# A change to a kernel

A Trainium2 kernel in raw Bass. Each change is traced through the code before it is run; then its result is given, and at the end why.

## The inputs

From the reference program:

~~~python
D_MODEL = 1024
BATCH = 1
SEQ = 128
DEPTH = 2
DEC_BATCH = 1
DEC_SEQ = 1024
PAST_LEN = 128
GRID_W = 64
N_MIXERS = 3
N_SC = len(range(0, DEPTH, N_MIXERS))
N_MLA = len(range(1, DEPTH, N_MIXERS))
N_HY = len(range(2, DEPTH, N_MIXERS))
D_FF = 4 * D_MODEL
MOD_CHUNKS = 6
EPS = 1e-6
N_HEADS = 16
QK_NOPE = 64
ROPE_DIM = 32
AXIS_ROPE = ROPE_DIM // 2
QK_DIM = QK_NOPE + ROPE_DIM
V_DIM = 64
Q_RANK = 384
KV_RANK = 256
ROPE_THETA = 10000.0
Q_BLOCK = 128
HY_EMB = 33
HY_BANDS = (HY_EMB - 1) // 2
HY_ORDER = 64
HY_TARGET = 1e-2
HY_FAST = 0.3
HY_SLOW = 1.5
kernel_name = 'hybrid_conv_mla_hyena_diffusion_step'
F32 = jnp.float32
~~~

The reference program's inputs, by name, type and shape:

~~~text
x_prompt: float32 [1, 128, 1024]
x_sample: float32 [1, 1024, 1024]
cache_ckv: float32 [1, 1, 128, 256]
cache_kpe: float32 [1, 1, 128, 32]
c: float32 [1, 1024]
c_ctx: float32 [1024]
norm1_g: float32 [2, 1024]
norm2_g: float32 [2, 1024]
mod_w: float32 [2, 1024, 6144]
mod_b: float32 [2, 6144]
mlp_w1: float32 [2, 1024, 4096]
mlp_w2: float32 [2, 4096, 1024]
sc_w_in: float32 [1, 1024, 3072]
sc_conv_w: float32 [1, 3, 1024]
sc_conv_b: float32 [1, 1024]
sc_w_out: float32 [1, 1024, 1024]
mla_w_dq: float32 [1, 1024, 384]
mla_q_norm_g: float32 [1, 384]
mla_w_uq: float32 [1, 384, 1536]
mla_w_dkv: float32 [1, 1024, 288]
mla_kv_norm_g: float32 [1, 256]
mla_w_ukv: float32 [1, 256, 2048]
mla_qn_g: float32 [1, 96]
mla_kn_g: float32 [1, 96]
mla_w_o: float32 [1, 1024, 1024]
hy_w_in: float32 [0, 1024, 3072]
hy_conv_w: float32 [0, 3, 3072]
hy_conv_b: float32 [0, 3072]
hy_f_w0: float32 [0, 33, 64]
hy_f_b0: float32 [0, 64]
hy_f_w1: float32 [0, 64, 64]
hy_f_b1: float32 [0, 64]
hy_f_w2: float32 [0, 64, 64]
hy_f_b2: float32 [0, 64]
hy_f_w3: float32 [0, 64, 2048]
hy_sin_freq: float32 [0, 64]
hy_bias: float32 [0, 1024]
hy_w_out: float32 [0, 1024, 1024]
~~~

## The kernel

This version passes the check below. Parts that the changes do not touch are left out, as marked.

~~~python
from contextlib import ExitStack
import concourse.bass as bass
from concourse import mybir
from concourse.alu_op_type import AluOpType as ALU
ACT = mybir.ActivationFunctionType
AX_X = mybir.AxisListType.X
F32 = mybir.dt.float32
F32R = mybir.dt.float32r
ds = bass.ds
P = 128
D = 1024
KT = D // P
NS, NP = 1024, 128
N = NS + NP
NT = N // P
TB = 384
BANK = 512
# ... lines 18 to 20 left out
MODS = 6 * KT
# ... lines 22 to 24 left out
HEADS, NOPE, ROPE, QK, VD = 16, 64, 32, 96, 64
QR, KVR = 384, 256
QT, CT = QR // P, KVR // P
KEYS = N + 128
KTILES = KEYS // P
PROMPT_K, CACHE_K = 8, 9
# ... lines 31 to 47 left out
SKEW = 2
QUERY_UNITS = 5
ROWS_FREE = 5
# ... lines 51 to 56 stand in the diff
MLP_BLOCKS = CHUNKS * BLOCKS_CHUNK
B_IN = 0
B_OUT = B_IN + BLOCKS_IN
B_MLP0 = B_OUT + BLOCKS_OUT
B_LAT = B_MLP0 + MLP_BLOCKS
B_ATT = B_LAT + QT + CT + 1
B_WO = B_ATT + 2 * PAIRS
B_MLP1 = B_WO + BLOCKS_OUT
B_END = B_MLP1 + MLP_BLOCKS
VEC = {}
# ... lines 67 to 69 left out
    VEC[_name] = (_row, _row + _rows)
    _row += _rows
VROWS = _row
def block_words(b):
    if B_ATT <= b < B_WO:
        return QT * 2 * QK + CT * 2 * NOPE if (b - B_ATT) % 2 == 0 else CT * 2 * VD
# ... lines 76 to 78 left out
def block_stages(b):
    if B_ATT <= b < B_WO:
        return 0
    for start in (B_MLP0, B_MLP1):
# ... lines 83 to 89 stand in the diff
U_V, U_TURN, U_QK, U_MAX = 3, 6, 8, 1
U_PAIR = U_V + U_TURN + U_QK + U_MAX + U_TURN + U_MAX
U_LEAD = U_QK + U_TURN + U_MAX
def attention_released(b):
    p, odd = divmod(b - B_ATT, 2)
# ... lines 95 to 99 left out
        self.at, self.step, self.i = dict(at), {}, None
# ... lines 101 to 115 left out
def build(nc, T, outs):
    y_t, new_ckv, new_kpe = outs
    with ExitStack() as ctx:
# ... lines 119 to 139 left out
        trig = at("trig", [P, 2, NT, ROPE], F32, cursor[0] - 2 * D * 4)
        kpe_rot = at("kpe_rot", [P, KTILES, ROPE], F32, cursor[0] - 2 * D * 4 + 2 * NT * ROPE * 4)
        sums = at("sums", [P, N], F32, cursor[0] - N * 4)
# ... lines 143 to 148 left out
        rstd = new("rstd", [P, N])
        rot_cos, rot_sin, rot_a, rot_b = (
            at(f"rot{k}", [P, NT, ROPE], F32, cursor[0] - N * 4 + k * NT * ROPE * 4) for k in range(4))
        kpe = new("kpe", [P, KTILES, ROPE])
        kpe_sq = new("kpe_sq", [P, KTILES])
        g_q = new("g_q", [P, QK])
        g_k = new("g_k", [P, QK])
# ... lines 156 to 165 left out
        ql = at("ql", [P, QT, N], F32, G0)
        ckv = at("ckv", [P, CT, KEYS], F32, G0 + QT * N * 4)
# ... lines 168 to 173 left out
        ql_hi = at("ql_hi", [P, QT, N], F32R, H0)
        ql_lo = at("ql_lo", [P, QT, N], F32R, H0 + QT * N * 4)
        ckv_hi = at("ckv_hi", [P, CT, KEYS], F32R, H0 + 2 * QT * N * 4)
        ckv_lo = at("ckv_lo", [P, CT, KEYS], F32R, H0 + 2 * QT * N * 4 + CT * KEYS * 4)
# ... lines 178 to 193 left out
        p32, p_lo, p_hi = [], [], []
# ... lines 195 to 198 left out
        junk = new("junk", [P, KTILES * ROPE])
# ... lines 200 to 203 left out
        ps = nc.alloc_psum_tensor("ps", [P, 8 * BANK], F32)
        def bank(k, n=BANK):
# ... lines 206 to 217 left out
        def norm_tile(t):
            return ps[:, 6 * BANK + t % 8 * P:6 * BANK + (t % 8 + 1) * P]
# ... lines 220 to 241 left out
        mod_done = sem("mod_done")
# ... lines 243 to 245 left out
        stage_done = sem("stage_done")
        stage_free = sem("stage_free")
# ... lines 248 to 251 left out
        turn_out = sem("turn_out")
# ... lines 253 to 260 left out
        t_done = sem("t_done")
        h_hi_done = sem("h_hi_done")
        h_lo_done = sem("h_lo_done")
        h_free = sem("h_free")
        norm_mm = sem("norm_mm")
        norm_half = sem("norm_half")
        norm_ready = sem("norm_ready")
        hid_squared = sem("hid_squared")
        lat_done = sem("lat_done")
# ... lines 270 to 275 left out
        x_spilled = sem("x_spilled")
        x_back = sem("x_back")
        cache_loaded = sem("cache_loaded")
        new_stored = sem("new_stored")
# ... lines 280 to 302 left out
        def _(sp):
# ... lines 304 to 312 left out
            def load_mod(index):
# ... lines 314 to 316 left out
                if L.i is not None or L.at["m"] >= FIRST_MODS + 2:
                    sp.wait_ge(mod_done, L.count("m", 1))
# ... lines 319 to 349 left out
            sp.dma_start(kpe[:, CACHE_K, :], T["cache_kpe"][0, 0]).then_inc(gains_in, 16)
            sp.dma_start(g_q[:, :], T["mla_qn_g"].to_broadcast([P, QK])).then_inc(gains_in, 16)
            sp.dma_start(g_k[:, :], T["mla_kn_g"].to_broadcast([P, QK])).then_inc(gains_in, 16)
# ... lines 353 to 372 left out
            if LAYERS > 1:
                load(B_LAT)
                load(B_LAT + 1)
                sp.wait_ge(mod_done, 2 * MODS)
                sp.dma_start(trig[:, :, :, :], T["trig"]).then_inc(gains_in, 16)
                sp.wait_ge(stage_done, stages_through(B_LAT - 1))
                sp.dma_start(ckv[:, :, N:KEYS], T["cache_t"]).then_inc(cache_loaded, 16)
# ... lines 380 to 396 left out
            for j in range(KT):
                sp.wait_ge(stage_free, STAGES - KT + j + 1)
# ... lines 399 to 401 left out
        def _(pool):
# ... lines 403 to 405 left out
            pool.memset(ones[:, P // 2:P], 1.0).then_inc(stage_free, 1)
            pool.memset(eps[:, :], EPS).then_inc(stage_free, 1)
# ... lines 408 to 444 left out
            split_pairs(B_LAT // 2)
            if LAYERS > 1:
                split_pairs((B_ATT - B_LAT) // 2)
# ... lines 448 to 454 stand in the diff
                                            (qT_lo[0][QK:QROWS, :], 0.0, p_free),
                                            (qT_lo[1][QK:QROWS, :], 0.0, arena_ready),
                                            (kT_lo[0][QK:QROWS, :], 0.0, o_free), (kT_lo[1][QK:QROWS, :], 0.0, o_free),
# ... lines 458 to 463 left out
                split_lo(block_words(B_ATT))
# ... lines 465 to 482 left out
        def _(act):
# ... lines 484 to 486 left out
            def split_hi(words=WSLOT):
# ... lines 488 to 492 left out
                elif L.i is not None or b >= 2:
                    act.wait_ge(stage_done, L.count("b", 2, stages_through))
                act.activation(w_hi[s][:, 0:words], w_raw[s][:, 0:words], ACT.Copy).then_inc(w_hi_done, 1)
                L.at["b"] += 1
            def square(src, t, width):
                if L.i is not None or L.at["acc"] >= 2:
                    act.wait_ge(acc_done, L.count("acc", 1))
                act.activation(tmp[t][:, 0:N], src, ACT.Square, scale=width ** -0.5).then_inc(sq_done, 1)
                L.at["acc"] += 1
            def rms(out):
                C["rms"] += 1
                act.wait_ge(mean_mm, C["rms"])
                act.activation(root[:, :], mean_ps(L.at["s"]), ACT.Sqrt, bias=eps[:, 0:1]).then_inc(mean_root, 1)
                act.wait_ge(stage_done, L.at["s"] - 1)
                act.activation(cols3(out[:, :]), stage_ps(L.at["s"]), ACT.Copy).then_inc(stage_free, 1)
                L.at["s"] += 1
            def first_norm():
                for j in range(KT):
                    act.wait_ge(t_done, C["t"] + 1)
# ... lines 512 to 517 left out
                for a, z, c in SEGS:
                    ins = act.activation(h_hi[:, j, a:z], x[:, j, a:z], ACT.Identity, scale=gain[:, n, j, c:c + 1])
                ins.then_inc(h_hi_done, 1)
# ... lines 521 to 535 stand in the diff
            def out_blocks(n):
                with act.Fori(0, KT // 2 - 1) as i:
                    L.enter(i, b=2, s=2, acc=2)
# ... lines 539 to 547 left out
                for j in range(KT - 1):
                    act.wait_ge(h_free, C["free"] + j + 1)
# ... lines 550 to 556 left out
            def relu_of_stage():
                act.wait_ge(stage_done, L.count("s", 1))
                act.activation(cols3(tmp[0][:, 0:N]), stage_ps(L.at["s"]), ACT.Relu).then_inc(relu_done, 1)
                L.at["s"] += 1
                act.wait_ge(stage_free, L.count("s"))
            def relu_of_product(k):
                L.at["s"] += 1
                act.wait_ge(stage_free, L.count("s"))
# ... lines 565 to 571 left out
            def whole_high(n, j):
                act.wait_ge(t_done, C["t"] + 1)
# ... lines 574 to 578 left out
            def chunk(split_last=True, first=None, before_norm=None):
                for k in range(2 * HT):
                    if k < HT:
# ... lines 582 to 587 left out
                        act.activation(hid_hi[:, k, :], tmp[1][:, 0:N], ACT.Copy).then_inc(hid_hi_done, 1)
# ... lines 589 to 618 left out
            for j in range(KT):
                if j == 2:
                    act.wait_ge(row_mm, 1)
                    act.activation(cond_row[:, :, :].rearrange("p c n -> p (c n)"), ps[:, 0:2 * D],
                                   ACT.Copy).then_inc(row_out, 1)
# ... lines 624 to 628 left out
            act.wait_ge(mod_done, FIRST_MODS)
            first_norm()
            def in_blocks(last=False):
                for k in range(6):
                    if k % 3 == 0:
                        act.wait_ge(stage_done, L.count("s", 1))
                        act.wait_ge(stage_free, L.count("s"))
                        act.activation(cols3(tmp[0][:, 0:N]), stage_ps(L.at["s"]), ACT.Copy).then_inc(stage_free, 1)
# ... lines 637 to 644 left out
            act.wait_ge(stage_free, L.at["s"] - 3)
            for j in range(KT):
                if j < KT - 1:
                    act.wait_ge(h_free, j + 1)
                else:
                    split_hi()
                    act.wait_ge(stage_free, L.at["s"])
                act.activation(h_hi[:, j, 0:N], v32[:, j, :], ACT.Copy).then_inc(h_hi_done, 1)
# ... lines 653 to 695 stand in the diff
                    A.at["u"] += 1
                def v_unit(k, i):
                    a, z = groups(KTILES, 4)[i]
                    b0 = unit_ps(k)
                    unit_high(v_cols(v_hi, a, z), ps[:, b0:b0 + (z - a) * 2 * VD].rearrange(
                        "p (t h n) -> p t h n", h=2, n=VD))
                def turn_queries(k, s, i):
                    a, z = groups(NT, 4)[i]
# ... lines 704 to 718 left out
                def expanded(k, out, n, shape):
                    b0 = unit_ps(k)
                    rows_ = ps[:, b0:b0 + n]
                    act.wait_ge(unit_done, A.count("u", -1))
                    act.activation(out, shape(rows_), ACT.Copy)
                    act.activation(rows_, rows_, ACT.Square).then_inc(unit_sq, 1)
                    A.at["u"] += 1
                def q_unit(k, i):
                    a, z = groups(NT, 2)[i]
                    expanded(k, q_tok[:, a:z, :, :].rearrange("p t h n -> p (t h n)"), (z - a) * 2 * QK, lambda v: v)
                def k_unit(k, i):
# ... lines 730 to 740 stand in the diff
                        turn_queries(2 * i + 1, 1, i)
                def expand_and_turn(k):
                    for i in range(3):
                        q_unit(k + 2 * i, i)
                        turn_keys(k + 2 * i + 1, 1, i)
                    for i in (3, 4):
                        q_unit(k + 3 + i, i)
# ... lines 748 to 753 left out
                def step(head, j):
# ... lines 755 to 759 left out
                    act.activation(p32[s][:, 0:n], bank(3 + pos % 2, n), ACT.Exp, scale=SCALE).then_inc(p_exp, 1)
                    act.wait_ge(p_exp, A.count("j", -1))
                    act.activation(p_hi[s][:, 0:n], p32[s][:, 0:n], ACT.Copy).then_inc(p_hi_done, 1)
                    A.at["j"] += 1
                def output(head, qb, p):
# ... lines 765 to 773 left out
                    act.activation(sums[to, cols], pv_ps(g, of, n), ACT.Copy).then_inc(o_free, 1)
                def pair(last, p):
                    for pos in range(2 * STEPS):
# ... lines 777 to 794 left out
                        if j == SPLIT_AT and not last:
                            split_hi(block_words(B_ATT + 1) if head == 0 else WSLOT)
                        if pos in (14, STEPS + 9 + LAG):
                            output(head, 0, p)
                        if pos in (STEPS + 6, STEPS + 7):
                            output(0, pos - STEPS - 5, p)
                    output(1, 1, p)
# ... lines 802 to 808 stand in the diff
                split_hi(block_words(B_ATT))
                A.at["u"] += U_MAX
                with act.Fori(0, PAIRS - 1) as p:
# ... lines 812 to 821 left out
        def _(pe):
# ... lines 823 to 836 left out
            def stage(w0, tiles, src, ready=None, free=None, wide=False):
                s, slot = L.at["s"], L.at["b"] % 2
                pe.wait_ge(stage_free, L.count("s", 1))
                for k in range(tiles):
# ... lines 841 to 846 left out
                    if free and k < tiles - 1:
                        ins.then_inc(free, 1)
                ins.then_inc(stage_done, 1)
# ... lines 850 to 852 left out
            def skewed_blocks(ready, wide=False):
                for k in range(KT + SKEW):
# ... lines 855 to 860 left out
                    for n in range(2):
# ... lines 862 to 865 left out
                        if t == 0:
                            weights(n)
                            pe.wait_ge(stage_free, L.count("s", 1 - n))
                        if n == 0:
                            ready(t)
                        ins = three(token_tiles(s, wide), t, t == 0, t == KT - 1,
                                    [w_hi[slot][:, t * P:(t + 1) * P], w_lo[slot][:, t * P:(t + 1) * P]],
                                    [lambda c, h=h: h[:, t, tile_cols(c, wide)] for h in (h_hi, h_lo)])
                        if t == KT - 1:
# ... lines 875 to 882 stand in the diff
                                    start=True, stop=True)
                ins.then_inc(mean_mm, 1)
                C["rms"] += 1
            def norm_broadcast():
                pe.wait_ge(mean_inverse, C["rms"])
                for t in range(NT - 1):
                    ins = pe.matmul(norm_tile(t), root[:, t:t + 1].to_broadcast([P, P]), ident[:, :],
                                    start=True, stop=True)
                ins.then_inc(norm_mm, 1)
            def norm_last():
                C["norm"] += 1
                pe.wait_ge(norm_half, C["norm"])
                pe.matmul(norm_tile(NT - 1), root[:, NT - 1:NT].to_broadcast([P, P]), ident[:, :],
                          start=True, stop=True).then_inc(norm_mm, 1)
            def h_block(ready=None, free=None, wide=False):
                weights()
                stage(lambda k: k * P, KT, (h_hi, h_lo), ready, free, wide)
                L.at["b"] += 1
            def h_ready(base):
                return lambda k: pe.wait_ge(h_lo_done, base + k + 1)
# ... lines 903 to 908 left out
            def cond_rows():
                for c in range(2):
                    for k in range(KT):
                        ins = pe.matmul(ps[:, c * D + k * P:c * D + (k + 1) * P],
# ... lines 913 to 919 stand in the diff
                    ins = pe.transpose(ps[:, b * BANK + k * P:b * BANK + k * P + rows_], src, ident[0:rows_, 0:rows_])
                ins.then_inc(turn_mm, 1)
                C["turn"] += 1
            def sum_squares(n):
                s = L.at["s"]
                C["acc"] += n
                pe.wait_ge(acc_done, C["acc"])
                pe.wait_ge(stage_free, max(s - 1, 2))
                for t in range(NT):
                    ins = pe.matmul(mean_ps(s)[:, t:t + 1], tmp[2][:, t * P:(t + 1) * P], ones[:, 0:1],
                                    start=True, stop=True)
                ins.then_inc(mean_mm, 1)
                C["rms"] += 1
                pe.wait_ge(mean_inverse, C["rms"])
                for t in range(NT):
                    ins = pe.matmul(stage_ps(s)[:, t // 3, t % 3 * P:(t % 3 + 1) * P],
                                    root[:, t:t + 1].to_broadcast([P, P]), ident[:, :], start=True, stop=True)
                ins.then_inc(stage_done, 1)
                L.at["s"] += 1
            def first_down_block():
                weights()
                slot = L.at["b"] % 2
                for half, t in DOWN_ORDER:
                    if t == 0:
                        pe.wait_ge(stage_free, L.count("s", 1 - half))
# ... lines 945 to 951 left out
                    if t == HT - 1:
                        ins.then_inc(stage_done, 1)
# ... lines 954 to 970 left out
            def mlp():
                chunk(h_ready(C["h"]))
                C["h"] += 2 * KT
                pe.wait_ge(h_lo_done, C["h"])
# ... lines 975 to 1000 left out
            def out_blocks():
                skewed_blocks(h_ready(C["h"]))
                with pe.Fori(1, KT // 2 - 1) as i:
                    L.enter(i - 1, b=2, s=2)
                    for k in range(2):
                        h_block()
                    L.leave(KT // 2 - 2)
                h_block()
                h_block(free=h_free)
                C["h"] += KT
# ... lines 1011 to 1033 stand in the diff
                        pe.wait_ge(unit_free, A.count("u", back))
                    return unit_ps(k)
                def unit_end(ins):
                    ins.then_inc(unit_done, 1)
                    A.at["u"] += 1
                def q_unit(k, i):
                    if i == 0:
                        weights()
                    a, z = groups(NT, 2)[i]
                    b0 = unit(k)
                    for t in range(a, z):
                        out = ps[:, b0 + (t - a) * 2 * QK:b0 + (t - a + 1) * 2 * QK]
                        for kt in range(QT):
                            cols = slice(kt * 2 * QK, (kt + 1) * 2 * QK)
                            ins = three([(out, 0)], kt, kt == 0, kt == QT - 1,
# ... lines 1049 to 1057 stand in the diff
                    b0 = unit(k)
                    for t in range(a, z):
                        out = ps[:, b0 + (t - a) * 2 * VD:b0 + (t - a + 1) * 2 * VD].rearrange(
                            "p (h n) -> p h n", h=2)
                        for kt in range(CT):
                            ins = three([(out, 0)], kt, kt == 0, kt == CT - 1,
                                        [r[:, kt, t * P:(t + 1) * P] for r in (ckv_hi, ckv_lo)],
                                        [lambda _, w=w: w[:, w0:w0 + 2 * CT * VD].rearrange(
                                            "p (h k n) -> p h k n", h=2, k=CT)[:, :, kt, :]
# ... lines 1067 to 1148 left out
                def pair(last):
# ... lines 1150 to 1175 left out
                                turn_part(k, pos == TURN_K)
                            if pos == ROWS_A:
                                max_unit(k + U_TURN)
# ... lines 1179 to 1185 stand in the diff
                turn_part(U_QK, True)
                for t in range(NT):
                    max_tile(0, t, t % 2 * 5 * BANK, min(t, 1))
# ... lines 1189 to 1202 left out
        def _(dve):
# ... lines 1204 to 1206 left out
            def own(ins):
                ins.then_inc(dve_self, 1)
                S.at["n"] += 1
                dve.wait_ge(dve_self, S.count("n"))
            def shifts_out():
                dve.wait_ge(mod_mm, KT)
                dve.tensor_tensor(mod[:, 0:KT, :], shift_ps.rearrange("p (k c) -> p k c", c=2),
                                  mod_bias[:, 0:KT].unsqueeze(2).to_broadcast([P, KT, 2]), ALU.add).then_inc(mod_done, KT)
                L.at["m"] += KT
            def first_gain(k):
# ... lines 1217 to 1223 left out
                dve.tensor_scalar(gain[:, 0, k, :], mod_acc[:, slot, :], scale_bias[:, k:k + 1],
                                  vec[:, g0 + k:g0 + k + 1], ALU.add, ALU.mult).then_inc(mod_done, 1)
                L.at["m"] += 1
                dve.wait_ge(mod_done, L.at["m"])
            def first_norm():
                def scaled(k):
                    if C["h"]:
                        dve.wait_ge(h_lo_done, C["h"])
# ... lines 1232 to 1234 left out
                    ins.then_inc(t_done, 1)
# ... lines 1236 to 1242 left out
                dve.wait_ge(stage_free, L.at["s"])
                scaled(0)
                shifts_out()
                for k in range(KT):
# ... lines 1247 to 1249 left out
                    dve.wait_ge(t_done, C["t"] - (1 if k + 1 < KT else 0))
# ... lines 1251 to 1255 left out
                    ins.then_inc(h_lo_done, 1)
            def mod_next(index):
# ... lines 1258 to 1260 left out
                for c, product in enumerate((mod_prod, raw)):
                    ins = dve.tensor_tensor_reduce(product, raw, cond_row[:, c, :], 1.0, 0.0, ALU.mult, ALU.add,
                                                   mod_acc[:, slot, c:c + 1])
                own(ins)
                dve.tensor_scalar(mod[:, ds(index, 1), :].rearrange("p a c -> p (a c)"), mod_acc[:, slot, :],
# ... lines 1266 to 1272 stand in the diff
                C["turn"] += 1
            def no_squares():
                own(dve.memset(tmp[2][:, 0:N], 0.0))
            def add_square(t):
                if L.i is not None or L.at["acc"] >= 1:
                    dve.wait_ge(acc_done, L.count("acc"))
                dve.wait_ge(sq_done, L.count("acc", -1))
                dve.tensor_tensor(tmp[2][:, 0:N], tmp[2][:, 0:N], tmp[t][:, 0:N], ALU.add).then_inc(acc_done, 1)
                L.at["acc"] += 1
            def inverse_root(whole=True):
                C["rms"] += 1
                dve.wait_ge(mean_root, C["rms"])
                dve.reciprocal(root[:, :], root[:, :]).then_inc(mean_inverse, 1)
                L.at["s"] += 1
                if whole:
                    dve.wait_ge(stage_free, L.at["s"])
            def norm_gain(n):
                scale = n // 2 * MODS + (3 * (n % 2) + 1) * KT
                dve.wait_ge(mod_done, scale + KT)
# ... lines 1292 to 1301 left out
            def low_tile(n, j):
# ... lines 1303 to 1307 left out
                ins.then_inc(h_lo_done, 1)
            def norm_inverse():
                C["rms"] += 1
                dve.wait_ge(mean_root, C["rms"])
                dve.reciprocal(root[:, :], root[:, :]).then_inc(mean_inverse, 1)
                C["norm"] += 1
            def low_rows(dst, src, hi, first, end):
                n = src.shape[2]
                for j in range(first, end):
                    C["h"] += 1
                    dve.wait_ge(h_hi_done, C["h"])
                    dve.tensor_tensor(dst[:, j, 0:n], src[:, j, :], hi[:, j, 0:n].bitcast(F32),
                                      ALU.subtract).then_inc(h_lo_done, 1)
            def residual(j, gate):
                dve.wait_ge(stage_done, L.count("s", 1))
                dve.wait_ge(stage_free, L.count("s"))
# ... lines 1324 to 1327 left out
                ins.then_inc(stage_free, 1)
# ... lines 1329 to 1358 left out
            def whole_row(n, j):
                dve.wait_ge(h_lo_done, C["h"])
# ... lines 1361 to 1363 left out
                ins.then_inc(t_done, 1)
                C["t"] += 1
            def whole_low(n, j, behind):
                C["h"] += 1
                dve.wait_ge(t_done, C["t"] - behind)
# ... lines 1369 to 1373 left out
                ins.then_inc(h_lo_done, 1)
# ... lines 1375 to 1381 left out
            def square_of_product(k):
                dve.wait_ge(stage_done, L.count("s", 1))
                dve.wait_ge(norm_ready, C["norm"])
                dve.wait_ge(hid_squared, C["first"] + k)
                dve.tensor_copy(row_shift[:, k % 2, :], shift_row(L.at["s"]))
                dve.tensor_tensor(cols3(tmp[0][:, 0:N]), stage_ps(L.at["s"]), cols3(rstd[:, :]),
                                  ALU.mult).then_inc(stage_free, 1)
                L.at["s"] += 1
            def square_of_stage(k):
                dve.wait_ge(relu_done, L.count("hid", -1))
                if k == 0:
                    dve.wait_ge(stage_free, L.count("s"))
                else:
                    dve.wait_ge(hid_lo_done, L.count("hid"))
                dve.scalar_tensor_tensor(cols3(tmp[1][:, 0:N]), stage_ps(L.at["s"]), 0.0,
                                         cols3(tmp[0][:, 0:N]), ALU.max, ALU.mult).then_inc(stage_free, 1)
                L.at["s"] += 1
                dve.wait_ge(stage_free, L.count("s"))
            def chunk(gate, m0, first=None, before_norm=None):
                for k in range(2 * HT):
# ... lines 1402 to 1413 left out
                    else:
                        for half in range(2):
                            j = (k - HT) * 2 + half
                            if first is not None:
                                dve.wait_ge(t_done, C["t"])
# ... lines 1419 to 1438 left out
            def mlp(layer, mods):
                gate = layer * MODS + 5 * KT
                dve.wait_ge(h_lo_done, C["h"])
# ... lines 1442 to 1468 left out
            dve.wait_ge(h_lo_done, C["h"])
# ... lines 1470 to 1474 left out
            def in_group(i, f, last=False):
                mod_next(i * 6 + (FIRST_MODS + 3 * f))
                L.at["s"] += 1
                dve.wait_ge(stage_done, L.count("s", 1))
                dve.wait_ge(stage_free, L.count("s"))
# ... lines 1480 to 1483 left out
                ins.then_inc(stage_free, 1)
                L.at["s"] += 1
                mod_next(i * 6 + (FIRST_MODS + 3 * f + 1))
                dve.wait_ge(stage_free, L.count("s"))
# ... lines 1488 to 1495 left out
                dve.wait_ge(stage_done, L.count("s", 1))
# ... lines 1497 to 1501 left out
                ins.then_inc(stage_free, 1)
# ... lines 1503 to 1516 left out
            if LAYERS > 1:
                dve.wait_ge(norm_ready, C["norm"])
                def latent_out(j, dst):
                    dve.wait_ge(stage_done, L.at["s"] - 1)
                    if j >= 2:
                        dve.wait_ge(lat_done, j - 1)
                    dve.tensor_copy(row_shift[:, j % 2, :], shift_row(L.at["s"]))
                    dve.tensor_tensor(cols3(dst), stage_ps(L.at["s"]), cols3(rstd[:, :]), ALU.mult).then_inc(stage_free, 1)
                    L.at["s"] += 1
                def sum_latent(n):
                    no_squares()
# ... lines 1528 to 1558 stand in the diff
                for s in range(2):
                    ins = dve.tensor_tensor(halves(rot_sin[:, :, :])[:, :, :, s, :], halves(trig[:, 1, :, :])[:, :, :, s, :],
# ... lines 1561 to 1581 stand in the diff
                    A.at["u"] += 1
                def unit_low(out, in_, hi):
                    A.at["hi"] += 1
                    dve.wait_ge(unit_hi, A.count("hi"))
                    unit_out(dve.tensor_tensor(out, in_, hi.bitcast(F32), ALU.subtract))
                A.at["hi"] = A.at["sq"] = A.at["rot"] = 0
                def v_unit(k, i):
                    a, z = groups(KTILES, 4)[i]
# ... lines 1590 to 1596 left out
                def turn_keys(k, s, i):
# ... lines 1598 to 1600 left out
                    dve.wait_ge(unit_hi, A.count("hi"))
# ... lines 1602 to 1609 left out
                def unit_sums(k, first, rows_, n):
# ... lines 1611 to 1613 left out
                    unit_out(dve.tensor_reduce(ssq[:, first:first + rows_],
                                               ps[:, b0:b0 + rows_ * n].rearrange("p (r n) -> p r n", n=n), AX_X, ALU.add))
                def q_unit(k, i):
                    a, z = groups(NT, 2)[i]
                    unit_sums(k, 2 * a, 2 * (z - a), QK)
                def k_units(k):
                    for i, (a, z) in enumerate(groups(KTILES, 4)):
                        unit_sums(k + i, 2 * NT + 2 * a, 2 * (z - a), NOPE)
                    dve.wait_ge(unit_free, A.count("u"))
# ... lines 1623 to 1631 stand in the diff
                        v_unit(2 * i, i)
                        turn_queries(2 * i + 1, 1, i)
                def expand_and_turn(k, before):
                    for i in range(3):
                        q_unit(k + 2 * i, i)
                        turn_keys(k + 2 * i + 1, 1, i)
                    for i in (3, 4):
                        q_unit(k + 3 + i, i)
                        if i == 3 and before is not None:
# ... lines 1641 to 1669 left out
                def max_out(t, first=0):
                    n = NP if t == NT - 1 else NS + P
                    dve.wait_ge(max_mm, A.count("m", -1))
                    dve.tensor_reduce(row_max[:, t:t + 1], ps[:, first:first + n], AX_X, ALU.max).then_inc(max_free, 1)
# ... lines 1674 to 1693 left out
                def pair(first, last, p, before):
# ... lines 1695 to 1711 left out
                    if not last:
                        turn_units(U_V + U_TURN + U_QK + U_MAX, 0)
                        for t in range(NT):
                            max_out(t)
                        max_rows(U_V + U_TURN + U_QK + U_MAX + U_TURN, 0)
                        for piece in range(2):
# ... lines 1718 to 1727 stand in the diff
                pair(True, False, 0, None)
                with dve.Fori(1, PAIRS - 1) as p:
                    A.enter(p - 1, u=U_PAIR, g=6, m=2 * NT, r=1, hi=U_V + 2 * U_TURN, sq=U_QK, rot=1)
# ... lines 1731 to 1752 left out
def groups(n, size):
    return [(a, min(a + size, n)) for a in range(0, n, size)]
def halves(ap):
    return ap.rearrange("p t (a s d) -> p t a s d", a=2, s=2)
def v_cols(t, a, z):
    return t[:, a:z, :].rearrange("p t (g n) -> p t g n", g=3)[:, :, 0:3:2, :]
def constants():
# ... lines 1760 to 1763 left out
    trig = np.zeros((P, 2, NT, ROPE), np.float32)
# ... lines 1765 to 1806 left out
_OUTS = [((P, KT, N), "float32"), ((P, CT, NP), "float32"), ((1, 1, NP, ROPE), "float32")]
def kernel(**inputs):
# ... lines 1809 to 1819 left out
    for i, (shape, dtype) in enumerate(_OUTS):
        outs.append(nc.dram_tensor(f"out_{i}_dram", shape, mybir.dt.from_np(_np.dtype(dtype)), kind="ExternalOutput").ap())
    build(nc, tensors, outs)
    r = _run(nc, [arrays], core_ids=[0])
    y, ckv, kpe = (r.results[0][f"out_{i}_dram"] for i in range(len(_OUTS)))
    y = _np.ascontiguousarray(y.transpose(2, 1, 0)).reshape(N, D)
    ckv = _np.ascontiguousarray(ckv.transpose(2, 1, 0)).reshape(1, 1, NP, KVR)
    return y[None, NS:], y[None, :NS], ckv, kpe
~~~

## The check

Each version is built for the chip and then run in the instruction-level simulator with its race detector on. The run must end, and the outputs must be finite and agree with the reference within bounds. A version can fail by a data race, a semaphore race, a deadlock, NaN or inf, wrong values, a read of memory that it has not written, or a refusal by the build. The simulator fills memory that was never written with NaN and refuses most reads of bytes that still belong to an earlier tile.

## Change 1, to the kernel above

~~~diff
--- before.py
+++ after.py
@@ -51,6 +51,7 @@
 NC = 2
 HN = N + NC
 MEAN_AT, RMS_AT = 4, 6
+LAT_MEAN_AT, LAT_RMS_AT = 5, 7
 FIRST_SHIFTS, FIRST_GAINS = 3, 2
 DOWN_ORDER = [(0, 0), (0, 1), (0, 2), (1, 0), (1, 1), (0, 3), (1, 2), (1, 3)]
 BLOCKS_IN, BLOCKS_OUT, BLOCKS_CHUNK = 3 * KT, KT, 2 * HT
@@ -83,7 +84,7 @@
         if start <= b < start + MLP_BLOCKS:
             return 1 if (b - start) % BLOCKS_CHUNK < HT else 2
     return 1
-NORM_STAGES = {B_IN: 1, B_LAT + QT + 1: 1, B_ATT: 1}
+NORM_STAGES = {B_IN: 1}
 def stages_through(b):
     return sum(block_stages(k) for k in range(0, b + 1)) + sum(n for k, n in NORM_STAGES.items() if k <= b)
 STAGES = 2 + stages_through(B_END - 1)
@@ -448,7 +449,7 @@
             if LAYERS > 1:
                 split_lo(block_words(B_ATT))
                 split_lo(block_words(B_ATT + 1))
-                pool.wait_ge(h_lo_done, 5 * KT + QT + CT)
+                pool.wait_ge(lat_done, QT + CT + 1)
                 pool.wait_ge(x_spilled, 16)
                 done = {}
                 for part, value, signal in ((v_hi[:, :, VD:2 * VD], 1.0, p_free), (v_lo[:, :, VD:2 * VD], 0.0, p_free),
@@ -521,15 +522,19 @@
             def high_shifts(n):
                 shift = shift_of(n)
                 act.activation(h_hi[:, :, N:HN], mod[:, shift:shift + KT, :], ACT.Copy).then_inc(shift_hi, 1)
-            def norm_roots():
+            def norm_half_out(out):
                 C["rms"] += 1
                 act.wait_ge(mean_mm, C["rms"])
                 act.activation(root[:, :], norm_mean, ACT.Sqrt, bias=eps[:, 0:1]).then_inc(mean_root, 1)
                 C["norm"] += 1
                 act.wait_ge(norm_mm, 2 * C["norm"] - 1)
-                act.activation(rstd[:, 0:NS], ps[:, 6 * BANK:8 * BANK], ACT.Copy).then_inc(norm_half, 1)
+                act.activation(out[:, 0:NS], ps[:, 6 * BANK:8 * BANK], ACT.Copy).then_inc(norm_half, 1)
+            def norm_last_out(out):
                 act.wait_ge(norm_mm, 2 * C["norm"])
-                act.activation(rstd[:, NS:N], norm_tile(NT - 1), ACT.Copy).then_inc(norm_ready, 1)
+                act.activation(out[:, NS:N], norm_tile(NT - 1), ACT.Copy).then_inc(norm_ready, 1)
+            def norm_roots():
+                norm_half_out(rstd)
+                norm_last_out(rstd)
             def stream_square(j, t):
                 act.wait_ge(stage_free, L.count("s"))
                 square(x[:, ds(j, 1), :].rearrange("p a n -> p (a n)"), t, D)
@@ -653,43 +658,45 @@
             out_blocks(1)
             mlp(0)
             if LAYERS > 1:
-                def latent_high(hi, t, n):
+                def latent_high(hi, t, n, free=None):
                     for j in range(n):
+                        if free is not None:
+                            act.wait_ge(h_free, free + j + 1)
                         act.wait_ge(t_done, C["t"] + 1)
                         act.activation(hi[:, j, :], t[:, j, :], ACT.Copy).then_inc(h_hi_done, 1)
                         C["t"] += 1
                 def latent_bias(j, dst):
-                    act.wait_ge(stage_free, first_latent + j + (2 if j > QT else 1))
+                    act.wait_ge(stage_free, first_latent + j + 1)
                     for a, z, c in SEGS:
                         ins = act.activation(dst[:, a:z], dst[:, a:z], ACT.Identity, bias=row_shift[:, j % 2, c:c + 1])
                     ins.then_inc(lat_done, 1)
                     act.wait_ge(lat_done, j + 1)
                 norm_roots()
                 first_latent = L.at["s"]
+                def latent_square(j):
+                    if j < QT:
+                        latent_bias(j, ql[:, j, :])
+                        square(ql[:, j, :], j % 2, QR)
+                    else:
+                        latent_bias(j, ckv[:, j - QT, 0:N])
+                        square(ckv[:, j - QT, 0:N], (j - QT) % 2, KVR)
                 for k in range(QT + CT + 1):
+                    if k > 0:
+                        latent_square(k - 1)
+                    if k == QT:
+                        norm_half_out(sums)
+                    if k == QT + CT:
+                        latent_high(ql_hi, ql, QT, C["free"])
+                        C["free"] += KT - 1
+                        norm_half_out(sums)
                     split_hi(block_words(L.at["b"]))
                     L.at["s"] += 1
                     if k == 0:
                         act.wait_ge(h_lo_done, 5 * KT)
                         act.dma_start(x_dram, x[:, :, :]).then_inc(x_spilled, 16)
-                    if 1 <= k <= QT:
-                        latent_bias(k - 1, ql[:, k - 1, :])
-                        square(ql[:, k - 1, :], (k - 1) % 2, QR)
                     if k == QT:
-                        rms(sums)
-                    if k == QT + CT - 1:
-                        for j in range(CT):
-                            latent_bias(QT + j, ckv[:, j, 0:N])
-                            square(ckv[:, j, 0:N], j % 2, KVR)
+                        norm_last_out(sums)
                 latent_bias(QT + CT, kpe_t[:, :])
-                act.wait_ge(stage_done, L.at["s"] - 2)
-                latent_high(ql_hi, ql, QT)
-                rms(sums)
-                act.wait_ge(cache_loaded, 16)
-                latent_high(ckv_hi, ckv, CT)
-                act.dma_start(new_ckv, ckv[:, :, NS:N]).then_inc(new_stored, 16)
-                act.wait_ge(turn_out, len(groups(NT, 4)))
-                act.dma_start(new_kpe[0, 0], kpe[:, PROMPT_K, :]).then_inc(new_stored, 16)
                 def unit_high(out, in_):
                     act.wait_ge(unit_done, A.count("u", -1))
                     act.activation(out, in_, ACT.Copy).then_inc(unit_hi, 1)
@@ -730,11 +737,20 @@
                     a, z = groups(KTILES, 4)[i]
                     expanded(k, k_tok[:, a:z, :, 0:NOPE], (z - a) * 2 * NOPE,
                              lambda v: v.rearrange("p (t h n) -> p t h n", h=2, n=NOPE))
-                def qk_units(k):
-                    for i in range(5):
+                def first_units(k):
+                    q_unit(k, 0)
+                    norm_last_out(sums)
+                    act.wait_ge(cache_loaded, 16)
+                    for i in (1, 2):
+                        q_unit(k + i, i)
+                        latent_high(ckv_hi[:, i - 1:i, :], ckv[:, i - 1:i, :], 1)
+                    act.dma_start(new_ckv, ckv[:, :, NS:N]).then_inc(new_stored, 16)
+                    for i in (3, 4):
                         q_unit(k + i, i)
                     for i in range(3):
                         k_unit(k + 5 + i, i)
+                    act.wait_ge(turn_out, len(groups(NT, 4)))
+                    act.dma_start(new_kpe[0, 0], kpe[:, PROMPT_K, :]).then_inc(new_stored, 16)
                 def value_and_turn():
                     for i in range(3):
                         v_unit(2 * i, i)
@@ -802,7 +818,7 @@
                     output(1, 2, p)
                     A.at["p"] += 1
                 act.wait_ge(x_spilled, 16)
-                qk_units(0)
+                first_units(0)
                 token_rstd()
                 turn_part(U_QK, False)
                 turn_part(U_QK, True)
@@ -875,8 +891,8 @@
                             ins.then_inc(stage_done, 1)
                 L.at["s"] += 2
                 L.at["b"] += 2
-            def norm_means():
-                C["acc"] += KT
+            def norm_means(n=KT):
+                C["acc"] += n
                 pe.wait_ge(acc_done, C["acc"])
                 for t in range(NT):
                     ins = pe.matmul(norm_mean[:, t:t + 1], tmp[2][:, t * P:(t + 1) * P], ones[:, 0:1],
@@ -913,7 +929,7 @@
                                         cond[:, k, c:c + 1].to_broadcast([P, P]), ident[:, :], start=True, stop=True)
                 ins.then_inc(row_mm, 1)
             def turn(pieces, out_free):
-                b = 6 + C["turn"] % 2
+                b = 7 - C["turn"] % 2
                 if out_free > 0:
                     pe.wait_ge(turn_out, out_free)
                 for k, (src, rows_) in enumerate(pieces):
@@ -1011,23 +1027,37 @@
             out_blocks()
             mlp()
             if LAYERS > 1:
+                def norm_inside(n):
+                    def at_tile(k):
+                        if k == LAT_MEAN_AT:
+                            norm_means(n)
+                        if k == LAT_RMS_AT:
+                            norm_broadcast()
+                    return at_tile
+                def last_first(k):
+                    if k == 0:
+                        norm_last()
                 skewed_blocks(h_ready(C["h"]), True)
-                for k in range(2, QT + 1):
+                for k in range(2, QT):
                     h_block(wide=True)
-                sum_squares(QT)
-                for k in range(QT + 1, QT + CT):
+                h_block(norm_inside(QT), wide=True)
+                h_block(last_first, wide=True)
+                for k in range(QT + 2, QT + CT):
                     h_block(wide=True)
-                h_block(wide=True)
+                h_block(norm_inside(CT), h_free, True)
                 C["h"] += KT
-                sum_squares(CT)
-                pe.wait_ge(mod_done, 2 * MODS)
-                pe.wait_ge(lat_done, QT + CT + 1)
-                for a, z in groups(NT, 4):
+                def turn_rotary(i):
+                    a, z = groups(NT, 4)[i]
+                    if i == 0:
+                        pe.wait_ge(mod_done, 2 * MODS)
+                        pe.wait_ge(lat_done, QT + CT + 1)
+                    if i == 1:
+                        pe.wait_ge(norm_ready, C["norm"])
                     turn([(kpe_t[:, t * P:(t + 1) * P], P) for t in range(a, z)], C["turn"] - 1)
                 A = Place(j=0, u=0, g=0, m=0, tok=0)
-                C["h"] += QT + CT
+                C["h"] += QT
                 pe.wait_ge(h_lo_done, C["h"])
-                pe.wait_ge(stage_free, L.at["s"])
+                pe.wait_ge(stage_free, L.at["s"] - L.at["s"] % 2)
                 def unit(k):
                     back = 0 if k == 0 else 2
                     if A.i is not None or A.at["u"] > back:
@@ -1049,9 +1079,16 @@
                                         [r[:, kt, t * P:(t + 1) * P] for r in (ql_hi, ql_lo)],
                                         [lambda _, w=w: w[:, cols] for w in (w_hi[0], w_lo[0])])
                     unit_end(ins)
-                def qk_units(k):
+                def first_units(k):
                     for i in range(5):
                         q_unit(k + i, i)
+                        if i == 0:
+                            norm_last()
+                        elif i < 4:
+                            turn_rotary(i - 1)
+                    C["h"] += CT
+                    pe.wait_ge(h_lo_done, C["h"])
+                    pe.wait_ge(stage_free, L.at["s"])
                     kv_units(k + 5, 0, QT * 2 * QK)
                 def kv_unit(k, slot, w0, i):
                     a, z = groups(KTILES, 4)[i]
@@ -1179,7 +1216,7 @@
                     if not last:
                         for pos in range(LAG - 1):
                             scores(pos, pos)
-                qk_units(0)
+                first_units(0)
                 A.at["tok"] += 1
                 pe.wait_ge(arena_ready, 2)
                 turn_part(U_QK, False)
@@ -1266,7 +1303,7 @@
                                   mod_bias[:, ds(index, 1)], None, ALU.add).then_inc(mod_done, 1)
                 L.at["m"] += 1
             def turn_out_(outs):
-                b = 6 + C["turn"] % 2
+                b = 7 - C["turn"] % 2
                 dve.wait_ge(turn_mm, C["turn"] + 1)
                 ins = outs(b * BANK)
                 ins.then_inc(turn_out, 1)
@@ -1528,31 +1565,34 @@
                     for j in range(n):
                         add_square(j % 2)
                 def latent_norm(t, n, g0):
-                    inverse_root()
+                    dve.wait_ge(norm_ready, C["norm"])
                     for j in range(n):
                         dve.scalar_tensor_tensor(t[:, j, 0:N], t[:, j, 0:N], vec[:, g0 + j:g0 + j + 1], sums[:, :],
                                                  ALU.mult, ALU.mult).then_inc(t_done, 1)
                         C["t"] += 1
                 for j in range(QT):
                     latent_out(j, ql[:, j, :])
-                sum_latent(QT)
+                    if j == 0:
+                        no_squares()
+                    if j > 0:
+                        add_square((j - 1) % 2)
+                add_square((QT - 1) % 2)
+                norm_inverse()
                 latent_out(QT, ckv[:, 0, 0:N])
                 latent_norm(ql, QT, VEC["q_norm_g"][0])
                 for j in range(1, CT):
                     latent_out(QT + j, ckv[:, j, 0:N])
-                sum_latent(CT)
+                no_squares()
+                for j in range(CT):
+                    add_square(j % 2)
+                dve.wait_ge(t_done, C["t"])
+                for j in range(QT):
+                    dve.wait_ge(h_free, 2 * (KT - 1) + QT + 1 + j)
+                    low_rows(ql_lo, ql, ql_hi, j, j + 1)
+                norm_inverse()
                 latent_out(QT + CT, kpe_t[:, :])
-                dve.wait_ge(t_done, C["t"])
-                low_rows(ql_lo, ql, ql_hi, 0, QT)
-                latent_norm(ckv, CT, VEC["kv_norm_g"][0])
-                dve.wait_ge(t_done, C["t"])
-                dve.wait_ge(cache_loaded, 16)
-                low_rows(ckv_lo, ckv, ckv_hi, 0, CT)
-                for a, z in groups(NT, 4):
-                    turn_out_(lambda b: dve.tensor_copy(kpe[:, a:z, :], ps[:, b:b + (z - a) * P].rearrange(
-                        "p (k n) -> p k n", k=z - a)[:, :, P - ROPE:P]))
                 dve.wait_ge(gains_in, 16 * 4)
-                dve.wait_ge(turn_out, C["turn"])
+                dve.wait_ge(stage_free, L.at["s"])
                 def gains(g, tiles):
                     return g[:, NOPE:QK].unsqueeze(1).to_broadcast([P, tiles, ROPE])
                 dve.tensor_tensor(rot_cos[:, :, :], trig[:, 0, :, :], gains(g_q, NT), ALU.mult)
@@ -1561,21 +1601,26 @@
                                             halves(gains(g_q, NT))[:, :, :, 1 - s, :], ALU.mult)
                 dve.tensor_tensor(g_col[:, :], vec[:, VEC["qn_col"][0]:VEC["qn_col"][1]],
                                   vec[:, VEC["kn_col"][0]:VEC["kn_col"][1]], ALU.mult)
-                own(dve.tensor_tensor(kpe_rot[:, :, :], kpe[:, :, :], gains(g_k, KTILES), ALU.mult))
-                dve.tensor_tensor(rot_a[:, :, :], kpe_rot[:, 0:NT, :], trig[:, 0, :, :], ALU.mult)
-                for s in range(2):
-                    ins = dve.tensor_tensor(halves(rot_b[:, :, :])[:, :, :, s, :],
-                                            halves(kpe_rot[:, 0:NT, :])[:, :, :, 1 - s, :],
-                                            halves(trig[:, 1, :, :])[:, :, :, s, :], ALU.mult)
-                own(ins)
-                own(dve.tensor_tensor(kpe_rot[:, 0:NT, :], rot_a[:, :, :], rot_b[:, :, :], ALU.add))
-                dve.wait_ge(x_spilled, 16)
-                for t in range(KTILES):
-                    ins = dve.tensor_tensor_reduce(junk[:, t * ROPE:(t + 1) * ROPE],
-                                                   kpe[:, t, :], kpe[:, t, :], 1.0, 0.0, ALU.mult,
-                                                   ALU.add, kpe_sq[:, t:t + 1])
-                own(ins)
-                dve.wait_ge(new_stored, 32)
+                def rotary_out(i):
+                    a, z = groups(NT, 4)[i]
+                    turn_out_(lambda b: dve.tensor_copy(kpe[:, a:z, :], ps[:, b:b + (z - a) * P].rearrange(
+                        "p (k n) -> p k n", k=z - a)[:, :, P - ROPE:P]))
+                def rotary_keys_ready():
+                    dve.wait_ge(turn_out, C["turn"])
+                    own(dve.tensor_tensor(kpe_rot[:, :, :], kpe[:, :, :], gains(g_k, KTILES), ALU.mult))
+                    dve.tensor_tensor(rot_a[:, :, :], kpe_rot[:, 0:NT, :], trig[:, 0, :, :], ALU.mult)
+                    for s in range(2):
+                        ins = dve.tensor_tensor(halves(rot_b[:, :, :])[:, :, :, s, :],
+                                                halves(kpe_rot[:, 0:NT, :])[:, :, :, 1 - s, :],
+                                                halves(trig[:, 1, :, :])[:, :, :, s, :], ALU.mult)
+                    own(ins)
+                    own(dve.tensor_tensor(kpe_rot[:, 0:NT, :], rot_a[:, :, :], rot_b[:, :, :], ALU.add))
+                    dve.wait_ge(x_spilled, 16)
+                    for t in range(KTILES):
+                        ins = dve.tensor_tensor_reduce(junk[:, t * ROPE:(t + 1) * ROPE],
+                                                       kpe[:, t, :], kpe[:, t, :], 1.0, 0.0, ALU.mult,
+                                                       ALU.add, kpe_sq[:, t:t + 1])
+                    own(ins)
                 A = Place(j=0, u=0, g=0, m=0, r=0)
                 def unit_out(ins):
                     ins.then_inc(unit_free, 1)
@@ -1623,9 +1668,19 @@
                     sk = ssq[:, 2 * NT:].rearrange("p (t h) -> p t h", h=2)
                     dve.tensor_tensor(sk, sk, kpe_sq[:, :].unsqueeze(2).to_broadcast([P, KTILES, 2]),
                                       ALU.add).then_inc(ssq_done, 1)
-                def qk_units(k):
-                    for i in range(5):
+                def first_units(k):
+                    latent_norm(ckv, CT, VEC["kv_norm_g"][0])
+                    q_unit(k, 0)
+                    dve.wait_ge(t_done, C["t"])
+                    dve.wait_ge(cache_loaded, 16)
+                    for i in (1, 2):
                         q_unit(k + i, i)
+                        low_rows(ckv_lo, ckv, ckv_hi, i - 1, i)
+                        rotary_out(i - 1)
+                    q_unit(k + 3, 3)
+                    rotary_out(2)
+                    q_unit(k + 4, 4)
+                    rotary_keys_ready()
                     k_units(k + 5)
                 def value_and_turn():
                     for i in range(3):
@@ -1718,10 +1773,11 @@
                             over_sums(piece, p)
                 for qb in range(3):
                     dve.memset(sums[:, qb * BANK:min((qb + 1) * BANK, N)], 1.0).then_inc(sums_used, 1)
-                qk_units(0)
+                first_units(0)
                 for part in range(7):
                     token_scale(part)
                 turn_units(U_QK, 0)
+                dve.wait_ge(new_stored, 32)
                 for t in range(NT):
                     max_out(t, t % 2 * 5 * BANK)
                 max_rows(U_QK + U_TURN, 0)
~~~

### Trace

1. The hunks in order.
   - Constants: LAT_MEAN_AT and LAT_RMS_AT are added. NORM_STAGES loses the B_LAT+QT+1 and B_ATT entries.
   - Pool: the wait on h_lo_done 5·KT+QT+CT becomes lat_done QT+CT+1.
   - ACT: norm_roots is split into norm_half_out and norm_last_out. The latent section is reordered, and first_units replaces qk_units.
   - PE: norm_means takes n. `turn` uses bank 7 - C%2. sum_squares is replaced by hooks inside the blocks, and the rotary turns move between q units.
   - DVE: the latent part is reordered, rotary_out and rotary_keys_ready are added, and the new_stored wait moves.

2. Stage numbering. Every sum_squares did L.at["s"] += 1 on PE, rms did so on ACT, and inverse_root did so on DVE. In the latent section each is replaced by norm_means, norm_half_out or norm_inverse, which leave s alone. The two removed NORM_STAGES entries match. latent_bias loses its "2 if j > QT" shift, which also matches. On ACT, the loop adds 1 per k, six in all (QT+CT+1 = 6). On DVE, latent_out adds 1 six times. The counts agree.

3. norm counters. PE order is norm_means(QT) and norm_broadcast in block k=3 (C["rms"] +1), norm_last in block 4 at tile 0 (C["norm"] +1), then norm_means(CT) and norm_broadcast in block 5, and norm_last after q_unit 0. Each broadcast increments norm_mm once and each norm_last once, so ACT's waits of 2·norm−1 and 2·norm are met. ACT runs norm_half_out at k==3 and norm_last_out later at k==3, then norm_half_out at k==5 and norm_last_out in first_units. C["norm"] goes up once per pair. DVE's norm_inverse adds norm once and waits mean_root at rms. latent_norm then waits norm_ready C["norm"]. These agree.

4. Does the loop wait in a circle around block 3? PE at block k=3, tile 4, needs acc_done for three squares.
   - ACT at loop k=3 runs latent_square(2), then norm_half_out, and only then split_hi of block 3.
   - That split_hi's position in b matters: PE block 3's weights must already be split. ACT's L.at["b"] at loop k is ahead of PE's.
   - The old code ran `split_hi(block_words(L.at["b"]))` at k, and act's split_hi waits `stage_done, L.count("b", 2, stages_through)`, meaning block b−2 is done.
   - ACT has split B_LAT and B_LAT+1 before the loop if out_blocks/mlp split two ahead. At loop k it then splits B_LAT+k+2 and waits block B_LAT+k. The total supports this: six splits here and one later `split_hi(block_words(B_ATT))` before the pair loop give B_LAT+2..B_LAT+7 (B_ATT is B_LAT+6), then a further one. The b−2 wait at k=0 is on stage 0, as the old latent_bias(k−1) at loop k wanted.
   - On that reading, latent_square(k−1) at loop k uses stages up to k−1, whose stage is done. Block 3's weights were split at loop k=1.
   - Block 3's mean needs squares 0..2, from latent_square(2) at loop k=3, which precedes split b=5. That split waits for block 3 to finish, so norm_half_out precedes it rightly.
   
   No circle appears.

5. Block 5 by the same run.
   - PE's h_block(norm_inside(CT), h_free, True) needs squares 3 and 4. ACT at k=5 runs latent_square(4), which needs DVE latent_out(4) and stage 4.
   - Next comes latent_high(ql_hi, ql, QT, C["free"]), which waits h_free free+1..free+3. PE increments h_free after tiles k < 7 of block 5. Does PE reach tile 2 before its mean at tile 5? Yes: the `ready` hook runs at tile 5, after tiles 0..4 have issued. ACT's h_free waits need tiles 0..2 only.
   - latent_high also waits t_done for ql, which DVE gives in latent_norm(ql), before latent_out(4).
   - PE's mean at tile 5 waits acc_done from DVE add_square, after no_squares, so it does not depend on ACT's norm. DVE's add_square for j=1 needs the square by ACT in latent_square(4), which precedes latent_high.
   
   So the chain proceeds.

6. DVE low_rows for ql: `dve.wait_ge(h_free, 2 * (KT - 1) + QT + 1 + j)` gives 14+4+j, or 18, 19, 20. h_free counts 7 per use; out_blocks twice gives 14, and C["free"] on ACT should be 14 then.
   - ql_hi occupies H0 for 3·1152·4 bytes. It replaces h_hi, whose tile is HN = 1154 words, so ql tile j spans words 1152j to 1152j+1151. That touches h_hi tiles j−1 and j, both read after free+j+1. This holds.
   - ql_lo starts at word 3456 and ends at 6911. h_hi tile 3 starts at 3462 and tile 2 ends at 3461. ql_lo tile 0 spans 3456..4607, touching tiles 2 and 3 (3462..4615), which needs four tiles freed, 18. Tile 1 spans 4608..5759 and touches tiles 3 and 4, needing 19. Tile 2 spans 5760..6911 and touches 4 and 5 (ends 6923), needing 20. All three match exactly.
   - Does PE produce 20 before the mean? That is tile 5's count, and DVE reaches these waits after its add_squares, so PE passes tile 5 freely.
   - PE at tile 7 calls norm_broadcast, which waits mean_inverse. DVE's norm_inverse comes after low_rows, which needs tile 5 (count 20) and ACT's ql highs. ACT does those before norm_half_out. No cycle.

7. ckv_hi and ckv_lo. ckv_hi starts at word 6912 and CT·KEYS = 2·1280 = 2560, so it ends at 9471. ckv_lo spans 9472..12031. h_hi spans 8·1154 = 9232 words, with h_lo probably behind it. The ckv highs come after q_unit 0 on ACT, which waits unit_done, so PE has finished block 5. These writes are ordered.

8. PSUM banks. norm_tile(t) uses banks 6 and 7: tiles 0..3 in bank 6, tiles 4..7 in bank 7, and tile 8 wraps to bank 6.
   - PE's first_units issues q_unit 0, then norm_last into bank 6, then turn_rotary(0) after q_unit 1, into bank 7 − C["turn"]%2.
   - Rotary 0 needs bank 7, which ACT read in norm_half_out; norm_last waited norm_half. Rotary 1 is in bank 6 and waits norm_ready. The flip of parity and the i == 1 wait fit C["turn"] even, the earlier parity on PE and DVE being the same expression.
   - norm_mean's bank is not printed. For wide blocks, token_tiles(s, wide) decides whether stages avoid banks 6 and 7; those lines are left out, but the block names and the earlier MEAN_AT/RMS_AT use the same layout.

9. Units against stages. PE waits `pe.wait_ge(stage_free, L.at["s"] - L.at["s"] % 2)` before the units, not all of s. The last stage is kpe_t, and q_unit writes at unit_ps(k), whose banks are left out. `pe.wait_ge(stage_free, L.at["s"])` follows before kv_units at k=5, and the turns wait lat_done. STAGES is the all-stages total: 2+stages_through.
   - With the two norm stages gone, the parity of the last latent stage is that of s−1. B_LAT's predecessors: 2 + 1 + 24 + 8 + MLP stages, where each chunk has HT blocks of 1 and HT of 2. HT = 4 by DOWN_ORDER, so 12 per chunk, with CHUNKS chunks (D_FF/512 = 8, so 96). The sum is 131, plus 6 gives 137, which is odd.
   - So the wait is for 136: all but the last stage, number 136 (even slot). Even stages would use the lower slot, banks 0..2.

10. Which banks do q units 0..4 use? unit_ps is unprinted, but unit(k) waits unit_free two back, so units alternate two regions. A q unit of 2 tiles needs 384 fp32 words, one bank. K units with 4·128 words need one bank. The max tiles use `t % 2 * 5 * BANK`, and scores use bank 3 + pos%2, which suggests units in upper banks. Could a q unit land on banks 0..2 while DVE still reads stage 136? The rounding form and the second wait before kv_units are consistent with q units outside that slot. The deciding line is left out, so this stays open.

11. `sums` and rotary buffers: sums sits at cursor−N·4 and rstd follows at the cursor. rot_cos, rot_sin, rot_a and rot_b are built at "cursor[0] - N * 4" after new("rstd"), so they alias rstd: 4·9·32 = 1152 words, all of it. DVE's latent_out reads rstd last for kpe_t. The rot_cos write comes after `dve.wait_ge(stage_free, L.at["s"])`, and that stage_free is posted by the latent_out product itself, which closes it. ACT writes `sums` now, not rstd, so no ACT write hits the rotary buffers.

12. ACT overwriting `sums` the second time: norm_half_out at k=5 follows latent_high(ql), which waited t_done of all three ql multiplies reading sums. That is ordered. trig and kpe_rot lie at cursor−2·D·4, with the mod region guarded by mod_done 2·MODS, as SP printed.

13. root: ACT writes root for the second norm after mean_mm. PE's norm_last, reading root tile 8, posts norm_mm, which norm_last_out waited at k==3. The next reuse is `norm_roots` later. DVE's in-place norm_inverse waits mean_root. Closed.

14. tmp[2]: DVE's no_squares memset for CT comes after latent_norm(ql), which waited norm_ready, so PE's first mean had read it. tmp[0] is written by square, which waits acc_done two back. At j=0 for ckv, DVE's read of tmp[0] for ql j=2 comes before PE's mean, whose mean_mm ACT waited for in norm_half_out at k==3. Closed.

15. Pool's moved wait. It fills v_hi, v_lo and the qT/kT parts once lat_done reaches 6 and x_spilled 16. Formerly h_lo_done 5·KT+QT+CT meant ckv_lo was written and all h reads were done. With lat_done at 6, PE's block 5 is done, since latent_bias(5) follows stage_free of that stage. v_hi's arena is not printed. If it aliased x, x_spilled covers it; if it aliased h, lat_done covers it. The parts tagged o_free and arena_ready follow the same gate. Overlap with kpe_t would already have been fatal, as kpe_t is read later.

16. kpe and junk. rotary_keys_ready reads kpe after turn_out. ACT's new_kpe DMA waits turn_out 3, counted by groups(NT, 4), with C["turn"] starting at 0. kpe_rot is ready before k_units. gains_in at 64 covers cache_kpe, g_q, g_k and trig. new_stored 32 now precedes max_out; the DMAs only read ckv and kpe, and G0 reuse of ckv is after the value units.

17. Unit order. ACT's q_unit 0 posts unit_sq before norm_last_out, while PE's norm_last follows q_unit 0. DVE first waits norm_ready in latent_norm(ckv), before its q_unit 0. PE q_unit 1 is the second unit and needs no unit_free, and unit 2 needs one. ACT's norm_last_out needs only norm_last. Next, ACT's latent_high waits t_done from latent_norm. DVE's low_rows(0) follows q_unit 1, which ACT did before latent_high 0. PE's ckv wait comes after unit 4. No cycle.

18. Forecast. Counts, aliases and tile-level thresholds match to the word. The riskiest access is q units beside the last latent stage, with unit_ps unprinted; the rounded stage_free wait and the later full wait answer it as far as the printed lines show. A pass is expected, with a PSUM or arena race as the alternative.

Verdict before the run: it passes the check (chance of passing: 73 in 100).

### Result

The version failed with a data race.

~~~text
PsumBankConflict: PSUM bank conflict (core 0): DVE READ(ps) and the earlier PE WRITE(ps) both use PSUM bank 0, partitions 0-31, and nothing orders them: the earlier instruction is PE instruction #7527 and engine DVE is only synchronized with PE instructions through #7513.
Prior Instruction I-6399 :  PE Matmult out=[dt.float32@ps_set+192:[[4096, 128], [1, 192]]] in=[dt.float32r@w_lo0_80_set+192:[[1024, 128], [1, 192]], dt.float32r@ql_hi_94_set+1280:[[3456, 128], [1, 128]]] start_tensor_calc=False stop_tensor_calc=False tile_size=(128, 128) tile_position=(0, 0) 
Current Instruction I-11070 : DVE TensorTensor out=[dt.float32@kpe_t_89_set:[[1152, 128], [1, 1152]]] in=[dt.float32@ps_set:[[4096, 128], [512, 3], [1, 384]], dt.float32@rstd_66_set:[[1152, 128], [1, 1152]]] op=AluOpType.mult  update:S[stage_free]++1
~~~

## Trying a fix

Step 10 left this open. The PE write at ps+192 reads `ql_hi`+1280 (1152+128: kt 1, t 1), so it is `q_unit` 0 with `b0` 0. The DVE read is the last `latent_out`: banks 0 to 2, `rstd`, into `kpe_t`. The line with `- L.at["s"] % 2` drops that stage's release when s is odd; the full wait comes only after five q units. A repair must hold unit 0 for that read; the full `stage_free` count does so, since `unit_ps` is not printed and cannot be re-slotted.
The change also moved `latent_norm(ckv, ...)` into DVE's `first_units`, behind the memsets of `sums` to 1.0. ACT's second `norm_half_out(sums)` fills `sums` before that read, so the memsets must follow `first_units(0)`.

~~~diff
--- before.py
+++ after.py
@@ -1058,5 +1058,5 @@
                 C["h"] += QT
                 pe.wait_ge(h_lo_done, C["h"])
-                pe.wait_ge(stage_free, L.at["s"] - L.at["s"] % 2)
+                pe.wait_ge(stage_free, L.at["s"])
                 def unit(k):
                     back = 0 if k == 0 else 2
@@ -1772,7 +1772,7 @@
                         for piece in range(2):
                             over_sums(piece, p)
+                first_units(0)
                 for qb in range(3):
                     dve.memset(sums[:, qb * BANK:min((qb + 1) * BANK, N)], 1.0).then_inc(sums_used, 1)
-                first_units(0)
                 for part in range(7):
                     token_scale(part)
~~~

The last `latent_out` needs only block 5 and the second `norm_inverse`, neither of which waits for a q unit, so the full count cannot close a circle. The memsets now follow the `t_done` wait after the `ckv` products. Their three increments of `sums_used` come later; its waiters are left out but likely sit in the pairs. The remaining risk is arena overlap in left-out lines: Pool's earlier fills, and `kpe_t` living beside the first q units. Chance of passing: 77 in 100.

The patched version failed with a data race.

~~~text
RaceCondition: Single-core race (core 0)
WRITE(rot2_69) without proper synchronization with prior op WRITE(rot2_69) which is Pool instruction #168, but this WRITE is only synchronized with Pool instructions through #158.
Prior Instruction I-725 :  PL TensorTensor wait:S[unit_sq]>=5 out=[dt.float32@rot2_69_set:[[288, 128], [1, 288]]] in=[dt.float32@q_tok_104_set+64:[[1728, 128], [192, 9], [1, 32]], dt.float32@rot0_67_set:[[288, 128], [1, 288]]] op=AluOpType.mult 
Current Instruction I-11105 : DVE TensorTensor wait:S[dve_self]>=124 out=[dt.float32@rot2_69_set:[[288, 128], [1, 288]]] in=[dt.float32@kpe_rot_59_set:[[320, 128], [1, 288]], dt.float32@trig_58_set:[[576, 128], [1, 288]]] op=AluOpType.mult 
~~~

### A second try, on top of the first

The first patch holds: its PSUM conflict no longer shows, and a fault it hid does. Pool's product of `q_tok` and rot0 writes rot2 (`rot_a`) after `unit_sq` 5. DVE's `rotary_keys_ready`, reading `kpe_rot` and `trig`, now writes rot2 after its `q_unit` 4. Before the change it ended before any unit was freed. PE's unit 4 has `u` 4 and waits for `unit_free` 2, so the fifth `unit_sq` is gated only by DVE's `q_unit` 0 and 1. For these counts to order the two, the keys must finish before `q_unit` 1 posts. PE issues the third turn before unit 4, so DVE can take all three turns first. That restores order for `rot_a` and `rot_b`.

~~~diff
--- before.py
+++ after.py
@@ -1674,12 +1674,12 @@
                     dve.wait_ge(t_done, C["t"])
                     dve.wait_ge(cache_loaded, 16)
+                    for i in range(3):
+                        rotary_out(i)
+                    rotary_keys_ready()
                     for i in (1, 2):
                         q_unit(k + i, i)
                         low_rows(ckv_lo, ckv, ckv_hi, i - 1, i)
-                        rotary_out(i - 1)
                     q_unit(k + 3, 3)
-                    rotary_out(2)
                     q_unit(k + 4, 4)
-                    rotary_keys_ready()
                     k_units(k + 5)
                 def value_and_turn():
~~~

The chain is keys, `unit_free` 2, PE unit 4, `unit_sq` 5, Pool's product. No circle forms: PE reaches the third turn after unit 3, which needs only `unit_free` 1 from DVE's `q_unit` 0, and the third turn needs only `turn_out` 1. ACT's units wait for PE, not for these turns. The risks left lie in unprinted arena addresses and Pool's waits, such as the earlier fills and buffers beside `kpe_t` or `ckv`. Chance of passing: 73 in 100.

The patched version passed the check.

The run confirms the patches together, not the `sums` move or the redundant later wait alone; no chip ran it. They cure both reported races, giving up the start of the q units beside the last latent stage and, on DVE, the turns between q units. "gated only" is false: the third turn also waits for `turn_out` 1. "needs only block 5" is too: `latent_out` also waits for `lat_done` 4.

## Why change 1 failed

The rule is in the Trainium skill's PSUM page: two engines on one bank and quadrant must be ordered. Before the change, PE's wait for every stage stood ahead of the first unit. `h_lo_done` cannot replace it, because DVE posts the `ql` lows before it reads the last stage. A chip would be harmed, by PSUM_COLLISION and wrong reads, or by an overwritten stage when PE runs first.

The runs showed a second fault. Scratch that two engines write needs a wait from the first writer's last use to the second's first write. Formerly DVE finished the key products before it freed any unit, and unit 4, hence the fifth `unit_sq`, waits for freed units. Once the keys stood behind `q_unit` 4, no count that Pool waited for covered them.

The trace in hindsight. Step 9 found that the wait leaves out the last stage and placed that stage in banks 0..2. Step 10 left the q units' banks open, and step 18 then let "the rounded stage_free wait and the later full wait" answer the question. The later wait stands behind all five q units, so it protects none.

Step 11 saw that the rotary buffers alias `rstd`, but checked them against `latent_out` and ACT. No step asked which other engine writes `rot_a` while the moved `rotary_keys_ready` runs; the second run showed that Pool does.

Step 10's "units alternate two regions" and step 17's "unit 2 needs one" are also false. `A.at["u"] > back` with back 2 first waits at unit 3. Step 4 puts block 3's mean at tile 4, but `LAT_MEAN_AT` is 5, and its first bullet calls ACT's split at k=3 that of block 3, where its last bullet rightly has block 5; neither slip touches the faults. Step 6's "out_blocks twice gives 14" is loose too: the block order has one such run before the latent blocks, and the other seven frees are those that ACT's earlier `act.wait_ge(h_free, j + 1)` counts. The 14 itself agrees with DVE's `2 * (KT - 1)`.

No step visited the `dve.memset(sums[...], 1.0)` printed just before `first_units(0)`. Step 12 checked only ACT's overwrite. The printed pair shows a race, or ones in place of the norm factors. No run reported it, and the patched version moves the memset behind `first_units(0)`.

To carry over. When a wait for all PSUM stages is weakened or moved later, check that every matmul issued before the full wait avoids the unreleased stage's banks and quadrants or is ordered behind its last read in another way. When a read or a write is moved later on an engine, check every engine's writes to that buffer that it now follows or meets, and for a moved write every engine's reads too.
